# A change to a kernel

A Trainium2 kernel in raw Bass. Each change is traced through the code before it is run; then its result is given, and at the end why.

## The inputs

From the reference program:

~~~python
D_MODEL = 1024
BATCH = 1
SEQ = 256
DEPTH = 2
GRID_W = 64
N_MIXERS = 2
NORM_EPS = 1e-6
ROPE_THETA = 10000.0
RET_HEADS = 4
RET_DK = 256
RET_DV = 512
RET_QK = RET_HEADS * RET_DK
RET_V = RET_HEADS * RET_DV
RET_CHUNK = 128
ATT_HEADS = 8
ATT_KV_HEADS = 2
ATT_HD = 128
ATT_GROUP = ATT_HEADS // ATT_KV_HEADS
ATT_Q = ATT_HEADS * ATT_HD
ATT_KV = ATT_KV_HEADS * ATT_HD
Q_BLOCK = 128
D_FF = 2816
N_EXPERTS = 8
TOP_K = 2
D_FF_EXPERT = 3584
kernel_name = 'hybrid_retention_gqa_moe_adaln_encoder'
_drawn_inputs = setup_inputs
def setup_inputs(seed: int = 0) -> dict:
    key = jax.random.key(seed)
    ks = iter(jax.random.split(key, 40))
    D = D_MODEL
    def nrm(shape, scale):
        return jax.random.normal(next(ks), shape, jnp.float32) * scale
    def gain(n):
        return 1.0 + nrm((n,), 0.02)
    a = 5.0 + jnp.arange(RET_HEADS, dtype=jnp.float32)
    base_logit = jnp.log(2.0 ** a - 1.0)
    inp = {}
    inp['x'] = nrm((BATCH, SEQ, D), 1.0)
    inp['c'] = nrm((BATCH, D), 1.0)
    inp['l0_ada_w'] = nrm((D, 6 * D), 0.5 * D ** -0.5)
    inp['l0_ada_b'] = nrm((6 * D,), 0.01)
    inp['l0_norm1_g'] = gain(D)
    inp['l0_norm2_g'] = gain(D)
    inp['l0_ret_w_in'] = nrm((D, 2 * RET_QK + 2 * RET_V), D ** -0.5)
    inp['l0_ret_decay_logit'] = base_logit[None, :] + nrm((2, RET_HEADS), 0.01)
    inp['l0_ret_gn_g'] = gain(RET_V)
    inp['l0_ret_w_out'] = nrm((RET_V, D), RET_V ** -0.5)
    inp['l0_ffn_w_gate'] = nrm((D, D_FF), D ** -0.5)
    inp['l0_ffn_w_up'] = nrm((D, D_FF), D ** -0.5)
    inp['l0_ffn_w_down'] = nrm((D_FF, D), D_FF ** -0.5)
    inp['l1_ada_w'] = nrm((D, 6 * D), 0.5 * D ** -0.5)
    inp['l1_ada_b'] = nrm((6 * D,), 0.01)
    inp['l1_norm1_g'] = gain(D)
    inp['l1_norm2_g'] = gain(D)
    inp['l1_attn_w_qkv'] = nrm((D, ATT_Q + 2 * ATT_KV), D ** -0.5)
    inp['l1_attn_q_norm_g'] = gain(ATT_HD)
    inp['l1_attn_k_norm_g'] = gain(ATT_HD)
    inp['l1_attn_w_out'] = nrm((ATT_Q, D), ATT_Q ** -0.5)
    inp['l1_moe_w_router'] = nrm((D, N_EXPERTS), D ** -0.5)
    inp['l1_moe_b_router'] = nrm((N_EXPERTS,), 0.01)
    inp['l1_moe_w_gate'] = nrm((N_EXPERTS, D, D_FF_EXPERT), D ** -0.5)
    inp['l1_moe_w_up'] = nrm((N_EXPERTS, D, D_FF_EXPERT), D ** -0.5)
    inp['l1_moe_w_down'] = nrm((N_EXPERTS, D_FF_EXPERT, D), D_FF_EXPERT ** -0.5)
    inp['final_ada_w'] = nrm((D, 2 * D), 0.5 * D ** -0.5)
    inp['final_ada_b'] = nrm((2 * D,), 0.01)
    inp['final_norm_g'] = gain(D)
    return inp
def setup_inputs(seed=0):
    import zlib
    import numpy as np
    out = dict(_drawn_inputs(seed))
    spreads = {}
    factors = {'l0_ada_b': 3.97,
     'l0_norm1_g': 5.802,
     'l0_norm2_g': 5.995,
     'l0_ret_gn_g': 6.686,
     'l1_ada_b': 4.733,
     'l1_norm1_g': 8.0,
     'l1_norm2_g': 18.632,
     'l1_attn_q_norm_g': 8.0,
     'l1_attn_k_norm_g': 8.0,
     'l1_moe_b_router': 29.209,
     'final_ada_b': 4.39,
     'final_norm_g': 7.756}
    for name, (base, spread) in spreads.items():
        noise = np.random.default_rng([zlib.crc32(name.encode()), seed]).standard_normal(out[name].shape)
        drawn = base * np.exp(spread * noise) if base else spread * noise
        out[name] = jnp.asarray(drawn.astype(out[name].dtype))
    for name, factor in factors.items():
        out[name] = (out[name] * factor).astype(out[name].dtype)
    return out
~~~

## The kernel

This version passes the check below. Parts that the changes do not touch are left out, as marked.

~~~python
from contextlib import ExitStack
import numpy as np
import concourse.bass as bass
from concourse import mybir
P = 128
D = 1024
SEQ = 256
TT = SEQ // P
KT = D // P
GRID_W = 64
RH, RDK, RDV = 4, 256, 512
RQK, RV = RH * RDK, RH * RDV
W_IN = 2 * RQK + 2 * RV
AH, AKV, AHD = 8, 2, 128
# ... lines 15 to 35 left out
N_FF = FF // FCH
# ... lines 37 to 44 left out
U_MOE = U_AOUT + 2 * (D // CB)
# ... lines 46 to 49 left out
SLOTS = 128
NOWHERE = 4096
N_TAB = 16
AC = 512
AK = KT // 2
A_IN = 8
A_FIN = A_IN
A_L1 = A_FIN + 4
A_FF = A_L1
A_AT = A_FF + N_FF - 1
A_END = A_AT + 2
# ... lines 61 to 63 left out
C_EPS = C_ONE + P
# ... lines 65 to 98 left out
def encoder(nc, x, l0_ada_w, l0_ada_b, l0_norm2_g, l0_ret_w_in, l0_ret_decay_logit,
# ... lines 100 to 104 left out
    with ctx:
# ... lines 106 to 120 left out
        ada_w = sb("ada_w", [2, AK, AC])
        xT0 = at("xT0", [AK, SEQ], ada_at)
        ada_b = sb("ada_b", [AC])
        ada_acc = sb("ada_acc", [2, AC])
# ... lines 125 to 144 left out
        warm = sb("warm", [8])
# ... lines 146 to 171 left out
        finrow = at("finrow", [AC], R + 62 * KW)
# ... lines 173 to 193 left out
        qtab = at("qtab", [2, TT, AHD], R + 62 * KW)
        ahs = at("ahs", [TT, 4, 10], R + 60 * KW)
        asm = at("asm", [AH, 4, TT], R + 61 * KW)
        hg_hi = at("hg_hi", [KT, SLOTS], R, F32R)
        hg_lo = at("hg_lo", [KT, SLOTS], R + 4 * KW, F32R)
        moe = at("moe", [TT, D], R + 8 * KW)
        hh = at("hh", [TT, D], R + 16 * KW, F32R)
        hl = at("hl", [TT, D], R + 24 * KW, F32R)
# ... lines 202 to 234 left out
        bank = ctx.enter_context(nc.psum_tensor("bank", [P, 8, 512], F32))
# ... lines 236 to 242 left out
        eps = cst[:, C_EPS:C_EPS + 1]
# ... lines 244 to 246 left out
        w_used = sem("w_used")
# ... lines 248 to 319 left out
        arope = sem("arope")
# ... lines 321 to 343 left out
        gath = sem("gath")
        hg_hi_done = sem("hg_hi_done")
        hg_lo_done = sem("hg_lo_done")
# ... lines 347 to 404 left out
        def _(sp):
            sp.sem_inc(w_used, RING)
# ... lines 407 to 418 left out
            def load(b, src, more=0):
                sp.wait_ge(w_used, b + more + 1)
# ... lines 421 to 424 left out
            def load_pair(b, k0, cols, more=0):
                sp.wait_ge(w_used, b + more + 1)
# ... lines 427 to 429 left out
            def load_ada(c, half, w, bias, col, more=0):
                sp.wait_ge(a_free[half], c + 1 + more)
                sp.dma_start(ada_w[:, half], rows(w)[:, AK * half:AK * half + AK, bass.ds(col, AC)]).then_inc(a_load[half], 16)
                if half == 0:
                    sp.dma_start(ada_b[0:1, :], bias.unsqueeze(0)[:, bass.ds(col, AC)]).then_inc(a_load[half], 16)
# ... lines 435 to 459 left out
            for u in range(4, 2 * N_IN):
                load_in(u)
                for a in ((u - 6,) if 6 <= u < 8 else (u - 8,) if 10 <= u else ()):
                    load_ada(a // 2, a % 2, l0_ada_w, l0_ada_b, 2 * D + (a // 2) * AC)
# ... lines 464 to 466 left out
            def load_fin(i):
                load_ada(A_FIN + i // 2, i % 2, final_ada_w, final_ada_b, (i // 2) * AC)
# ... lines 469 to 494 left out
            load_ada(A_FF + 1, 0, l1_ada_w, l1_ada_b, AC)
            with sp.Fori(0, (N_FF - 1) // 2 - 1) as it:
                for q in range(2, 4):
                    load_dense(it, q)
                    load_ada(A_FF + q - 1, 1, l1_ada_w, l1_ada_b, it * (2 * AC) + (q - 1) * AC, it * 2)
                    load_ada(A_FF + q, 0, l1_ada_w, l1_ada_b, it * (2 * AC) + q * AC, it * 2)
            load(U_QKV - 1, fd_v[:, 2 * (N_FF - 1):2 * N_FF, :])
            for k in range(6):
                if k == 3:
                    load_ada(A_AT - 1, 1, l1_ada_w, l1_ada_b, (A_AT - 1 - A_L1) * AC)
# ... lines 505 to 525 left out
            for half in range(2):
                load_ada(A_AT, half, l1_ada_w, l1_ada_b, (A_AT - A_L1) * AC)
            chunks(0, 0, 1, 4)
            load_ada(A_AT + 1, 0, l1_ada_w, l1_ada_b, (A_AT + 1 - A_L1) * AC)
            chunks(0, 0, 4, 5)
            load_ada(A_AT + 1, 1, l1_ada_w, l1_ada_b, (A_AT + 1 - A_L1) * AC)
# ... lines 532 to 544 left out
        def _(pool):
# ... lines 546 to 593 left out
            for n, tab in ((1, ktab), (0, qtab)):
# ... lines 595 to 649 left out
            for t in range(TT):
                for r, dst_ap in enumerate((moe[:, t, :], ysec[t][:, :])):
                    pool.wait_ge(w_used, m + (RING + U_END - 36 + 6 * (2 * t + r)))
# ... lines 653 to 659 left out
        def _(act):
# ... lines 661 to 665 left out
            def high(b, more=0, occ=0):
                act.wait_ge(w_load[b % RING], 32 * (b // RING + 1) + occ * 32)
                if b not in (U_FF + 1, U_QKV + 1):
                    act.wait_ge(w_used, RING + b - HRING + 1 + more)
                nc.scalar.copy(hi_of(b), stage[:, b % RING, :]).then_inc(hi_done, 1)
            def ada_take(c, dst_ap, more=0):
                act.wait_ge(a_sum, 2 + c + 1 + more)
                nc.scalar.copy(dst_ap, bank[:, 3, :]).then_inc(a_out, 1)
            def mod_at(col):
                return mods[:, :, :, :].rearrange("p a b d -> p (a b d)")[:, bass.ds(col, AC)]
            def norm(s, after=(0, 0), tiles=(0, 1)):
                if s != 3 and tiles[0] == 0:
                    nc.scalar.activation(warm[:, s:s + 1], eps, ACT.Sqrt)
# ... lines 679 to 684 left out
                for i, t in enumerate(tiles):
                    act.wait_ge(s_link, n_link[0] - len(tiles) + 1 + i)
                    nc.scalar.activation(root[:, t:t + 1], ssq[:, t:t + 1], ACT.Sqrt, scale=1.0 / D, bias=eps).then_inc(root_done, 1)
# ... lines 688 to 696 left out
            nc.scalar.activation(warm[:, 0:1], eps, ACT.Sqrt)
            for t in range(TT):
# ... lines 699 to 703 left out
                nc.scalar.activation(root[:, t:t + 1], ssq[:, t:t + 1], ACT.Sqrt, scale=1.0 / D, bias=eps).then_inc(root_done, 1)
# ... lines 705 to 719 left out
            def take_chunk(cc):
                act.wait_ge(w_used, RING + U_RET + in_ends(cc) + 1)
# ... lines 722 to 736 left out
            def decay(h):
                act.wait_ge(arg_done, h + 1)
                nc.scalar.activation(dec[:, h], dec[:, h], ACT.Exp, scale=-1.0).then_inc(dec_done, 1)
# ... lines 740 to 747 left out
            for u in range(4, 2 * N_IN + 1):
# ... lines 749 to 752 left out
                if u == 11:
                    ada_take(0, mod_at(2 * D))
                if u >= 14 and u % 2 == 0:
                    c = (u - 12) // 2
                    ada_take(c, mod_at(2 * D + c * AC))
                if u == 6:
                    act.wait_ge(aux_in, 48)
                    link(nc.scalar.activation(decexp[:, :], declog[:, :], ACT.Exp, scale=-1.0))
# ... lines 761 to 768 left out
            nc.scalar.activation(warm[:, 4:5], eps, ACT.Sqrt)
            q_take(1)
            k_take(1)
            def g_roots(h):
                act.wait_ge(mv_done, h + 1)
                i = slice(2 * h, 2 * h + 2)
                nc.scalar.activation(groot[:, i], gmv[:, i, 1], ACT.Sqrt, bias=eps).then_inc(groot_done, 1)
# ... lines 776 to 785 left out
            ada_take(A_IN - 1, mod_at(2 * D + (A_IN - 1) * AC))
# ... lines 787 to 806 left out
            def fin_take(a):
                if a:
                    act.wait_ge(row_out, 16 * a)
                ada_take(A_FIN + a, finrow[:, :])
                act.wait_ge(a_out, 1 + A_FIN + a + 1)
                act.dma_start(fin_dram[0:1, a * AC:(a + 1) * AC], finrow[0:1, :]).then_inc(row_out, 16)
# ... lines 813 to 823 left out
            nc.scalar.activation(warm[:, 1:2], eps, ACT.Sqrt)
            for t in range(TT):
                half_square(t, 0)
                link(nc.scalar.activation(gstat[:, 4 + t, 0:1], gstat[:, t, 0:1], ACT.Identity, scale=1.0 / D, bias=eps))
# ... lines 828 to 831 left out
            def f_silu_step(cc):
                act.wait_ge(w_used, RING + U_FF + 2 if isinstance(cc, int) and cc == 0 else cc * 3 + (RING + U_FF + 1))
# ... lines 834 to 838 left out
            def f_chunk(it, q, pair):
# ... lines 840 to 844 left out
                if pair:
                    ada_take(A_FF + q - 2, mod_at(it * (2 * AC) + (q - 2) * AC), it * 2)
# ... lines 847 to 859 left out
            ada_take(A_AT - 2, mod_at((A_AT - 2 - A_L1) * AC))
# ... lines 861 to 865 left out
            def head_roots(i):
                act.wait_ge(hsum, i + 1)
                hd = slice(AH, AH + AKV) if i == 0 else slice(4 * i - 4, 4 * i)
                nc.scalar.activation(ahs[:, :, 1, hd], ahs[:, :, 0, hd], ACT.Sqrt, scale=1.0 / AHD, bias=eps).then_inc(hroot, 1)
            def aq_take(i):
                act.wait_ge(aq_tr, i + 1)
                dst_ap = akT[:, :, :] if i == 0 else aqT[:, 2 * i - 2:2 * i, :]
                nc.scalar.copy(dst_ap, bank[:, AQ_BANK[i], :].rearrange("p (k n) -> p k n", k=2)).then_inc(aq_out, 1)
            def soft(h):
# ... lines 875 to 877 left out
                for t in range(TT):
                    ins = nc.scalar.activation(prob[:, h % 2, t, :], bank[:, 4 + h % 2, t * SEQ:(t + 1) * SEQ], ACT.Exp,
# ... lines 880 to 888 left out
                act.wait_ge(at_o, h + 1)
                nc.scalar.copy(oT_hi[:, h, :], bank[:, O_BANK[h], 0:SEQ]).then_inc(o_hi, 1)
            def high_o(k):
                b = U_AOUT + k
                act.wait_ge(w_load[b % RING], 32 * (b // RING + 1))
                nc.scalar.copy(hi_o(k), stage[:, b % RING, :]).then_inc(hi_done, 1)
            def qkv_copy(i):
                n = QKV_ORDER[i]
                act.wait_ge(w_used, RING + U_QKV + 2 * i + 2)
                for t in range(TT):
                    nc.scalar.copy(qkv[:, t, n * CB:(n + 1) * CB], bank[:, QKV_BANK[i][t], :]).then_inc(qkv_out, 1)
            def qkv_squares(i):
                if i:
                    act.wait_ge(hsum, i)
                cols = AKV * AHD if i == 0 else 4 * AHD
                for t in range(TT):
                    nc.scalar.activation(asq[:, t, 0:cols], bank[:, QKV_BANK[i][t], 0:cols], ACT.Square).then_inc(sq_done, 1)
            high(U_QKV + 3)
            qkv_copy(0)
            qkv_squares(0)
            high(U_QKV + 4)
            head_roots(0)
            high(U_QKV + 5)
            high_o(0)
            high_o(1)
            qkv_copy(1)
            aq_take(0)
            qkv_squares(1)
            aq_take(1)
# ... lines 918 to 927 stand in the diff
            qkv_copy(2)
            for h in range(AH):
                pT_take(h)
                if h == 0:
# ... lines 932 to 939 stand in the diff
                    act.wait_ge(r_in, 32)
                    nc.scalar.copy(wr_hl[:, :, 0:E], wr[:, :, :]).then_inc(r_w, 1)
                if h == AH - 2:
                    high_o(3)
            nc.scalar.activation(warm[:, 3:4], eps, ACT.Sqrt)
            o_take(AH - 1)
            def copy_rows(t):
                act.wait_ge(h_ready, 2 * 3 + t + 1)
                act.dma_start(h_dram[t * P:(t + 1) * P, :], hs[:, t, :]).then_inc(hrow_out, 16)
                nc.scalar.copy(hh[:, t, :], hs[:, t, :]).then_inc(hh_done, 1)
            def high_e(b, more=0, occ=0):
                act.wait_ge(w_load[b % RING], 32 * (b // RING + 1) + occ * 32)
                nc.scalar.copy(hi_e(b), stage[:, b % RING, :]).then_inc(hi_done, 1)
            high_e(U_MOE)
            norm(3, (10, 12), (0,))
            copy_rows(0)
            high_T(3, (0,))
            norm(3, (10, 12), (1,))
            high_T(3, (1,))
            copy_rows(1)
            act.wait_ge(w_used, RING + U_AOUT + 4)
            high_e(U_MOE + 1)
            high_e(U_MOE + 2)
            act.wait_ge(r_d, 1)
            nc.scalar.activation(rsm[:, :, 5, 0:1], rsm[:, :, 4, 0:1], ACT.Exp).then_inc(r_e, 1)
            high_e(U_MOE + 3)
            act.wait_ge(hl_done, 2)
            act.wait_ge(hrow_out, 32)
            high_e(U_MOE + 4)
            def take_gathered(w):
                act.wait_ge(gath, w * 2 + 1)
                nc.scalar.copy(hg_hi[:, :, :], bank[:, 6:8, :].rearrange("p b (k n) -> p (b k) n", k=4)).then_inc(hg_hi_done, 1)
            def take_rows(w):
                act.wait_ge(g_tr, w + 1)
                act.wait_ge(w_used, w * UNITS_ITEM + (RING + U_MOE - 4))
                nc.scalar.copy(hg_hi[:, :, :], bank[:, 6:8, :].rearrange("p b (k n) -> p (b k) n", k=4)).then_inc(hg_hi_done, 1)
# ... lines 976 to 983 left out
            def e_silu_step(n, used):
                act.wait_ge(w_used, used)
# ... lines 986 to 994 left out
            def take_out(w, used):
                act.wait_ge(w_used, used)
# ... lines 997 to 1020 left out
            for j in range(2, N_EC - 1):
                chunk(U_MOE - 2 + 6 * j, j, 0, 0)
                if j > 3:
                    ada_take(A_AT + j - 4, mod_at((A_AT + j - 4 - A_L1) * AC))
# ... lines 1025 to 1067 left out
        def _(dve):
# ... lines 1069 to 1125 left out
            def residual(s, order, used):
                m = mods[:, s % 2, 2]
                for (n, t, src), u in zip(order, used):
# ... lines 1129 to 1131 left out
                    else:
                        dve.wait_ge(w_used, RING + u)
# ... lines 1134 to 1308 left out
            dve.wait_ge(w_used, RING + U_FF - 1)
# ... lines 1310 to 1319 left out
            dve.wait_ge(w_used, RING + U_FF)
# ... lines 1321 to 1328 left out
            def f_low_act(cc, dst=faT_lo, part=faT_hi):
                dve.wait_ge(f_hi, cc + 1)
                nc.vector.tensor_tensor(dst[:, :, :], bank[:, 2, :].rearrange("p (k n) -> p k n", k=2),
                                        part[:, :, :].bitcast(F32), ALU.subtract).then_inc(f_lo, 1)
# ... lines 1333 to 1357 left out
            scale(2, A_L1 + 4)
            f_units(last, 1)
            ada(A_AT - 2, 1)
# ... lines 1361 to 1369 left out
            for t in range(TT):
                for n in range(2):
                    if t and n:
                        dve.wait_ge(w_used, RING + U_QKV)
# ... lines 1374 to 1407 left out
            def head_rope(first, m, tab, ready):
                dve.wait_ge(qkv_out, ready)
                dve.wait_ge(tab_done, 8)
                x = qkv[:, :, first * AHD:(first + m) * AHD]
                xh = x.rearrange("p t (h d) -> p t h d", h=m)
                part = slice(first // 2 % 2 * 2 * AHD, (first // 2 % 2 * 2 + m) * AHD)
                c, sn = apc[:, :, part], aps[:, :, part]
                for z, j in ((c, 0), (sn, 1)):
                    ins = nc.vector.tensor_tensor(z.rearrange("p t (h d) -> p t h d", h=m), xh,
                                                  tab[:, j, :, :].unsqueeze(2).to_broadcast([P, TT, m, AHD]), ALU.mult)
                link(ins)
                x, c, sn = (z.rearrange("p t (g s i) -> p t g s i", s=2, i=32) for z in (x, c, sn))
                nc.vector.tensor_tensor(x[:, :, :, 0, :], c[:, :, :, 0, :], sn[:, :, :, 1, :], ALU.subtract)
                return nc.vector.tensor_tensor(x[:, :, :, 1, :], c[:, :, :, 1, :], sn[:, :, :, 0, :], ALU.add)
# ... lines 1422 to 1433 left out
            for k in range(2):
                ada_step(A_AT - 1, k)
            low(U_QKV + 3)
            for k in range(2, 5):
                ada_step(A_AT - 1, k)
            link(head_rope(AH, AKV, ktab, TT))
# ... lines 1440 to 1443 left out
            nc.vector.tensor_tensor(kx, kx, ahs[:, :, 2, AH:AH + AKV].unsqueeze(3).to_broadcast([P, TT, AKV, AHD]),
                                    ALU.mult).then_inc(arope, 1)
            low(U_QKV + 5)
            for k in range(5, KT):
                ada_step(A_AT - 1, k)
            head_rope(0, 2, qtab, 2 * TT).then_inc(arope, 1)
            head_rope(2, 2, qtab, 2 * TT).then_inc(arope, 1)
            head_sums(1)
            low_o(0)
            head_scales(1)
            def row_max(h):
                dve.wait_ge(at_sc, h + 1)
                link(nc.vector.tensor_reduce(asm[:, h, 0, :], bank[:, 4 + h % 2, :].rearrange("p (t n) -> p t n", t=TT),
                                             AX.X, ALU.max))
                nc.vector.scalar_tensor_tensor(out=asm[:, h, 1, :], in0=asm[:, h, 0, :], scalar=-1.0,
                                               in1=ahs[:, :, 3, h], op0=ALU.mult, op1=ALU.mult).then_inc(at_max, 1)
            def row_norm(h):
                dve.wait_ge(at_exp, 2 * h + 2)
                link(nc.vector.reciprocal(asm[:, h, 3, :], asm[:, h, 2, :]))
                for t in range(TT):
                    p = prob[:, h % 2, t, :]
                    nc.vector.tensor_scalar(p, p, asm[:, h, 3, t:t + 1], None, ALU.mult).then_inc(at_norm, 1)
            def o_low(h):
                dve.wait_ge(o_hi, h + 1)
                nc.vector.tensor_tensor(oT_lo[:, h, :], bank[:, O_BANK[h], 0:SEQ], oT_hi[:, h, :].bitcast(F32),
                                        ALU.subtract).then_inc(o_lo, 1)
            row_max(0)
            row_max(1)
            low_o(1)
            row_norm(0)
            row_norm(1)
            row_max(2)
            head_sums(2)
            row_max(3)
# ... lines 1478 to 1487 stand in the diff
                row_norm(h + 2)
                o_low(h)
            scale(3, A_AT)
            low_o(2)
            row_norm(7)
            o_low(5)
            dve.wait_ge(r_w, 1)
            nc.vector.tensor_tensor(wr_hl[:, :, E:2 * E], wr[:, :, :], wr_hl[:, :, 0:E].bitcast(F32), ALU.subtract).then_inc(r_w, 1)
            low_o(3)
            o_low(6)
            o_low(7)
            def residual_tile(t):
                m = mods[:, 0, 2]
                for n in range(2):
                    cols = slice(n * CB, (n + 1) * CB)
                    if t == 0:
                        dve.wait_ge(ao_done, n + 1)
                    else:
                        dve.wait_ge(w_used, RING + U_AOUT + 3 + n)
                    link(nc.vector.tensor_tensor(hs[:, t, cols], bank[:, 2 * n + t, :], m[:, cols], ALU.mult))
                    nc.vector.tensor_tensor(xs[:, t, cols], xs[:, t, cols], hs[:, t, cols], ALU.add).then_inc(resid, 1)
            def norm_tile(s, t, after):
                m = mods[:, s % 2]
                dve.wait_ge(scale_done, s + 1)
                dve.wait_ge(resid, after)
                link(nc.vector.tensor_tensor(hs[:, t, :], xs[:, t, :], m[:, 1, :], ALU.mult))
                dve.wait_ge(root_done, 2 * s + t + 1)
                link(nc.vector.reciprocal(rstd[:, t:t + 1], root[:, t:t + 1]))
                nc.vector.scalar_tensor_tensor(out=hs[:, t, :], in0=hs[:, t, :], scalar=rstd[:, t:t + 1],
                                               in1=m[:, 0, :], op0=ALU.mult, op1=ALU.add).then_inc(h_ready, 1)
            def rows_low(t):
                dve.wait_ge(hh_done, t + 1)
                nc.vector.tensor_tensor(hl[:, t, :], hs[:, t, :], hh[:, t, :].bitcast(F32), ALU.subtract).then_inc(hl_done, 1)
# ... lines 1521 to 1534 left out
            link(nc.vector.tensor_tensor(both, bank[:, 0:2, E:2 * E], both, ALU.add))
            for step in range(4):
                for t in range(TT):
                    r = rsm[:, t]
                    if step == 0:
                        ins = nc.vector.max(r[:, 1, :], r[:, 0, :])
                    if step == 1:
                        ins = nc.vector.max_index(ridx[:, t, :], r[:, 1, :], r[:, 0, :])
                    if step == 2:
                        ins = nc.vector.tensor_copy(r[:, 2, :], ridx[:, t, :])
                    if step == 3:
                        nc.vector.tensor_scalar(r[:, 6, :], io8, r[:, 2, 0:1], None, ALU.is_equal)
                        ins = nc.vector.tensor_scalar(r[:, 7, :], io8, r[:, 2, 1:2], None, ALU.is_equal)
                link(ins)
            nc.vector.tensor_tensor(rsm[:, :, 8, :], rsm[:, :, 6, :], rsm[:, :, 7, :], ALU.add).then_inc(r_sel, 1)
            nc.vector.tensor_tensor(rsm[:, :, 4, 0:1], rsm[:, :, 1, 1:2], rsm[:, :, 1, 0:1], ALU.subtract).then_inc(r_d, 1)
            rows_low(1)
            dve.wait_ge(r_rank, 1)
            dve.wait_ge(r_sel, 1)
            ranks = bank[:, 2, 0:16].rearrange("p (t e) -> p t e", t=TT)
            link(nc.vector.scalar_tensor_tensor(out=rsm[:, :, 3, :], in0=ranks, scalar=1000.0,
                                                in1=rsm[:, :, 8, :], op0=ALU.add, op1=ALU.mult))
            link(nc.vector.tensor_scalar(pos[:, :, 0:E], rsm[:, :, 3, :], -1000.0, None, ALU.add))
            nc.vector.tensor_scalar(pos[:, :, E:2 * E], rsm[:, :, 3, :], -1000.0 - SLOTS, None, ALU.add)
            for t in range(TT):
                ins = nc.vector.tensor_scalar(pick[:, t, :], iota, pos[:, t, 0:1], None, ALU.is_equal)
            ins.then_inc(pick_done, 1)
            def choose(tile, col):
                for t in range(TT):
                    ins = nc.vector.tensor_scalar(tile[:, t, :], iota, pos[:, t, col], None, ALU.is_equal)
# ... lines 1565 to 1571 stand in the diff
                nc.vector.tensor_tensor(eact[:, :], bank[:, 1, :], esil[:, :], ALU.mult).then_inc(e_act, 1)
            def low_rows(w):
                dve.wait_ge(hg_hi_done, w + 1)
                nc.vector.tensor_tensor(hg_lo[:, :, :], bank[:, 6:8, :].rearrange("p b (k n) -> p (b k) n", k=4),
                                        hg_hi[:, :, :].bitcast(F32), ALU.subtract).then_inc(hg_lo_done, 1)
            def e_low_act(n, dst=eaT_lo, part=eaT_hi):
                dve.wait_ge(e_hi, n + 1)
                nc.vector.tensor_tensor(dst[:, :, :], bank[:, 2, :].rearrange("p (k n) -> p k n", k=4),
                                        part[:, :, :].bitcast(F32), ALU.subtract).then_inc(e_lo, 1)
            low_e(U_MOE + 1)
            low_gathered(0)
            low_e(U_MOE + 2)
            low_e(U_MOE + 3)
            q0 = slice(0, 1)
            link(nc.vector.tensor_scalar(rflag[q0, 0, :], bank[q0, 2, 16:24], float(SLOTS), None, ALU.is_gt))
            link(nc.vector.tensor_scalar(rflag[q0, 1, :], cst[q0, C_IOTA:C_IOTA + 8], -1.0, float(N_TAB), ALU.mult, ALU.add))
            link(nc.vector.tensor_tensor(rflag[q0, 2, :], rflag[q0, 0, :], rflag[q0, 1, :], ALU.mult))
            link(nc.vector.max(rflag[q0, 3, :], rflag[q0, 2, :]))
            link(nc.vector.tensor_copy(rtab[q0, 0:E], cst[q0, C_IOTA:C_IOTA + E]))
            link(nc.vector.tensor_copy(rtab[q0, N_TAB:N_TAB + E], cst[q0, C_IOTA:C_IOTA + E]))
            link(nc.vector.tensor_scalar(rtab[q0, E:N_TAB], rflag[q0, 3, :], -1.0, float(N_TAB), ALU.mult, ALU.add))
            link(nc.vector.tensor_scalar(rtab[q0, E:N_TAB], rtab[q0, E:N_TAB], float(E - 1), None, ALU.min))
            link(nc.vector.tensor_scalar(rtab[q0, N_TAB + E:2 * N_TAB], rtab[q0, E:N_TAB], float(E), None, ALU.add))
            link(nc.vector.tensor_reduce(rtab[q0, 2 * N_TAB + 1:2 * N_TAB + 2], rflag[q0, 0, :], AX.X, ALU.add))
            link(nc.vector.tensor_scalar(rtab[q0, 2 * N_TAB:2 * N_TAB + 1], rtab[q0, 2 * N_TAB + 1:2 * N_TAB + 2], float(E), None, ALU.add))
            nc.vector.tensor_copy(meta[q0, 0:2 * N_TAB + 2], rtab[q0, 0:2 * N_TAB + 2]).then_inc(r_meta, 1)
            def weigh_down(n):
                dve.wait_ge(dn_part, n + 1)
                cols = slice(n * CB, (n + 1) * CB)
                nc.vector.scalar_tensor_tensor(out=dnw[n][:, :], in0=bank[:, 4 + n, :], scalar=ix[:, 30:31],
# ... lines 1602 to 1642 left out
            for j in range(2, N_EC - 1):
                b, i = U_MOE - 2 + 6 * j, 4 * (j - 2)
                low_e(b)
                ada_step(A_AT + (i) // KT, (i) % KT)
                e_mul(j - 1, RING + b - 2)
                low_e(b + 1)
                ada_step(A_AT + (i + 1) // KT, (i + 1) % KT)
                low_e(b + 2)
                low_e(b + 3)
                ada_step(A_AT + (i + 2) // KT, (i + 2) % KT)
                e_low_act(j - 1)
                low_e(b + 4)
                ada_step(A_AT + (i + 3) // KT, (i + 3) % KT)
# ... lines 1656 to 1720 left out
        def _(pe):
            mm = nc.tensor.matmul
            def ada_sum(c, more=0):
                pe.wait_ge(a_acc, c + 1 + more)
                pe.wait_ge(a_out, c + 1 + more)
                mm(bank[:, 3, :], ones, ada_acc[:, c % 2, :], start=True, stop=True).then_inc(a_sum, 1)
            def keep_busy(n, b):
                for _ in range(n):
                    mm(bank[:, b, 0:P], ones, ident, start=True, stop=True)
# ... lines 1730 to 1740 left out
            def three(dst_ap, a_hi, a_lo, w_hi, w_lo, first, last):
                mm(dst_ap, a_hi, w_hi, start=first, stop=False)
                mm(dst_ap, a_hi, w_lo, start=False, stop=False)
                return mm(dst_ap, a_lo, w_hi, start=False, stop=last)
# ... lines 1745 to 1749 left out
            def product(b, more, nk, k0, lhs_hi, lhs_lo, dsts, first, last, hT_from=None, tell=False, each=None, between=None):
                h, l = unit(b, nk, more)
                for t, dst_ap in enumerate(dsts):
# ... lines 1753 to 1756 left out
                    for k in range(nk):
# ... lines 1758 to 1760 left out
                        ins = three(dst_ap, lhs_hi[:, k0 + k, tok], lhs_lo[:, k0 + k, tok], h[:, k, :], l[:, k, :],
# ... lines 1762 to 1764 left out
                ins.then_inc(w_used, 1)
            pe.wait_ge(const_in, 16)
            def sum_pre(half):
                pe.wait_ge(p_acc, half + 1)
                for j in range(2 * AK):
                    ins = mm(bank[:, COL_BANK[half], j:j + 1], pre_sum(half)[:, j // AK, (j % AK) * P:(j % AK + 1) * P],
# ... lines 1771 to 1798 left out
            keep_busy(8, 0)
            turn_x()
            keep_busy(24, 0)
            sum_pre(0)
            keep_busy(8, 0)
# ... lines 1804 to 1814 left out
            def scores(h):
# ... lines 1816 to 1819 left out
                for jt in range(TT):
                    for k in range(2):
                        ins = mm(bank[:, 6, jt * SEQ:(jt + 1) * SEQ], rqk[h][:, 1, k, jt * P:(jt + 1) * P],
                                 rqk[h][:, 0, k, :], start=(k == 0), stop=(k == 1))
                ins.then_inc(sc_done, 1)
            def values(h):
# ... lines 1826 to 1829 left out
                for t in range(TT):
                    for jt in range(TT):
                        ins = mm(bank[:, (7, 2)[t], :], dec[:, h, jt * SEQ + t * P:jt * SEQ + (t + 1) * P],
# ... lines 1833 to 1842 left out
            def out_half(i, t):
# ... lines 1844 to 1847 left out
                for k in range(4):
                    ins = three(bank[:, OUT[n][t], :], yT_hi[:, 4 * kg + k, tok], yT_lo[:, 4 * kg + k, tok], h[:, k, :], l[:, k, :],
                                kg == 0 and k == 0, kg == 3 and k == 3)
                if t:
                    ins.then_inc(w_used, 1)
# ... lines 1853 to 1902 left out
            def f_down(b, more, cc, first, last, lhs=(faT_hi, faT_lo), between=None):
                pe.wait_ge(f_lo, cc + 1)
                h, l = unit(b, 2, more)
                for t in range(TT):
                    if t and between is not None:
                        between()
                    for n in range(2):
                        for k in range(2):
                            tok, cols = slice(t * P, (t + 1) * P), slice(n * CB, (n + 1) * CB)
                            ins = three(bank[:, 4 + 2 * t + n, :], lhs[0][:, k, tok], lhs[1][:, k, tok],
# ... lines 1913 to 1915 left out
                ins.then_inc(w_used, 1)
            turn(1, (0,), 0)
            for t in range(TT):
                for j in range(2):
# ... lines 1920 to 1922 left out
                    for k in range(4):
                        if t == 0 and j == 1 and k == 3:
                            turn(1, (1,), 0)
                        ins = three(bank[:, t, :], hT_hi[:, 4 * j + k, tok], hT_lo[:, 4 * j + k, tok], h[:, k, :], l[:, k, :],
                                    j == 0 and k == 0, j == 1 and k == 3)
                    if t:
                        ins.then_inc(w_used, 1)
# ... lines 1930 to 1943 left out
            f_chunk(U_QKV - 7, 0, N_FF - 2, False, A_AT - 3)
            f_gate_up(U_QKV - 4, 0, N_FF - 1)
            f_down(U_QKV - 2, 0, N_FF - 2, False, False, between=lambda: f_turn(N_FF - 1))
            ada_sum(A_AT - 2)
# ... lines 1948 to 1952 left out
            def qkv_half(k, t, between=None):
                i, kg = k // 2, k % 2
                h, l = unit(U_QKV + k, 4)
                tok = slice(t * P, (t + 1) * P)
                for j in range(4):
                    if j == 3 and between is not None:
                        between()
                    ins = three(bank[:, QKV_BANK[i][t], :], hT_hi[:, 4 * kg + j, tok], hT_lo[:, 4 * kg + j, tok],
                                h[:, j, :], l[:, j, :], kg == 0 and j == 0, kg == 1 and j == 3)
                if t == TT - 1:
                    ins.then_inc(w_used, 1)
            def aq_turn(i):
                pe.wait_ge(arope, i + 1)
                for k in range(2):
                    for t in range(TT):
                        hd = AH + k if i == 0 else 2 * i - 2 + k
                        ins = nc.tensor.transpose(bank[:, AQ_BANK[i], k * SEQ + t * P:k * SEQ + (t + 1) * P],
                                                  qkv[:, t, hd * AHD:(hd + 1) * AHD], ident)
                ins.then_inc(aq_tr, 1)
            def a_scores(h):
                if h >= 2:
                    pe.wait_ge(at_exp, 2 * h - 2)
                for t in range(TT):
                    ins = mm(bank[:, 4 + h % 2, t * SEQ:(t + 1) * SEQ], aqT[:, h, t * P:(t + 1) * P],
# ... lines 1977 to 1986 left out
                ins.then_inc(at_tr, 1)
            def a_values(h):
                pe.wait_ge(at_pT, h + 1)
                if h >= 2:
                    pe.wait_ge(o_lo, h - 1)
                vo = (AH + AKV + h // (AH // AKV)) * AHD
                for k in range(TT):
                    ins = mm(bank[:, O_BANK[h], 0:SEQ], qkv[:, k, vo:vo + AHD], probT[:, h % 2, k, :],
                             start=(k == 0), stop=(k == TT - 1))
                ins.then_inc(at_o, 1)
            def ao_unit(k, t):
                kg, n = k // 2, k % 2
                pe.wait_ge(lo_done, U_AOUT + k + 1)
                h = hi_o(k).rearrange("p (k n) -> p k n", k=4)
                l = lo[:, (U_AOUT + k) % RING, :].rearrange("p (k n) -> p k n", k=4)
                tok = slice(t * P, (t + 1) * P)
                for j in range(4):
                    ins = three(bank[:, 2 * n + t, :], oT_hi[:, 4 * kg + j, tok], oT_lo[:, 4 * kg + j, tok],
                                h[:, j, :], l[:, j, :], kg == 0 and j == 0, kg == 1 and j == 3)
                if t == TT - 1:
                    ins.then_inc(w_used, 1)
                elif kg == 1:
                    ins.then_inc(ao_done, 1)
            turn(2, (0,), 2)
            for t in range(TT):
                for k in range(2):
                    pe.wait_ge(hT_done, 4 * 2 + 2 * t + k + 1)
                    qkv_half(k, t, (lambda: turn(2, (1,), 2)) if t == 0 and k == 1 else None)
            qkv_unit(2)
# ... lines 2016 to 2030 stand in the diff
                    pe.wait_ge(aq_out, 3)
                if h in (2, 4):
                    pe.wait_ge(aq_out, 4 + h // 4)
                if h + 2 < AH:
                    a_scores(h + 2)
# ... lines 2036 to 2043 stand in the diff
                    pe.wait_ge(o_lo, 4)
                    ao_unit(0, 0)
                if h == 6:
                    ao_unit(0, 1)
                    pe.wait_ge(aq_out, 5)
                if h == 7:
                    ao_unit(1, 0)
            a_values(AH - 1)
            ao_unit(1, 1)
            pe.wait_ge(o_lo, AH)
            for t in range(TT):
                ao_unit(2, t)
                ao_unit(3, t)
            pe.wait_ge(r_w, 2)
            for t in range(TT):
                turn(3, (t,))
                if t == 0:
                    keep_busy(16, 2)
            for t in range(TT):
                pe.wait_ge(hT_done, 4 * 3 + 2 * t + 2)
                tok = slice(t * P, (t + 1) * P)
                for k in range(KT):
# ... lines 2066 to 2072 stand in the diff
            mm(bank[:, 2, 8:16], ones, rsm[:, 0, 8, :], start=False, stop=True)
            mm(bank[:, 2, 16:24], ones, rsm[:, 0, 8, :], start=True, stop=False)
# ... lines 2075 to 2081 stand in the diff
                                     pick[:, t, :], start=(t == 0), stop=(t == TT - 1))
                    ins.then_inc(gath, 1)
            def unit_e(b, nk, more):
                pe.wait_ge(lo_done, b + 1 + more)
                h = hi_e(b).rearrange("p (k n) -> p k n", k=nk)
                l = lo[:, b % RING, :].rearrange("p (k n) -> p k n", k=nk)
                return h, l
            def index_rows(w):
                pe.wait_ge(pick_done, w + 2)
                for t in range(TT):
                    ins = mm(bank[:, 3, 0:9], pick_next[:, t, :].bitcast(F32), tokv[:, t, 0:9], start=(t == 0), stop=(t == TT - 1))
                ins.then_inc(put_tr, 1)
            def turn_pick(ready):
                pe.wait_ge(pick_done, ready)
                for t in range(TT):
                    nc.tensor.transpose(bank[:, 3, t * P:(t + 1) * P], pick[:, t, :].bitcast(F32), ident)
                for t in range(TT):
                    ins = mm(bank[:, 3, SEQ:SEQ + 1], pick[:, t, :].bitcast(F32), tokv[:, t, 9:10], start=(t == 0), stop=(t == TT - 1))
                ins.then_inc(put_tr, 1)
            def turn_rows(w):
                pe.wait_ge(grow_in, w * 16)
                for k in range(KT):
                    ins = nc.tensor.transpose(bank[:, 6 + k // 4, (k % 4) * P:(k % 4 + 1) * P], grow[:, k * P:(k + 1) * P], ident)
                ins.then_inc(g_tr, 1)
            def e_turn(n):
                pe.wait_ge(e_act, n + 1)
                for k in range(4):
                    ins = nc.tensor.transpose(bank[:, 2, k * P:(k + 1) * P], eact[:, k * P:(k + 1) * P], ident)
                ins.then_inc(e_tr, 1)
            def e_down_step(b, more, n, first, last, hi_a=eaT_hi, lo_a=eaT_lo, between=None):
                pe.wait_ge(e_lo, n + 1)
                for g in range(2):
                    h, l = unit_e(b + g, 2, more)
                    for c2 in range(2):
                        for k in range(2):
                            cols = slice(c2 * CB, (c2 + 1) * CB)
                            ins = three(bank[:, 4 + c2, :], hi_a[:, 2 * g + k, :], lo_a[:, 2 * g + k, :], h[:, k, cols],
                                        l[:, k, cols], first and g == 0 and k == 0, last and g == 1 and k == 1)
                    ins.then_inc(w_used, 1)
                    if g == 0 and between is not None:
                        e_turn(between)
            def e_down_last(b, more, n):
                pe.wait_ge(e_lo, n + 1)
                parts = [unit_e(b + g, 2, more) for g in range(2)]
                for c2 in range(2):
                    cols = slice(c2 * CB, (c2 + 1) * CB)
                    for k in range(4):
                        h, l = parts[k // 2]
                        ins = three(bank[:, 4 + c2, :], eaT2_hi[:, k, :], eaT2_lo[:, k, :], h[:, k % 2, cols], l[:, k % 2, cols],
                                    False, k == 3)
                    ins.then_inc(dn_part, 1)
            def scatter():
                pe.wait_ge(put_done, extra + (E + 1))
                for n in range(2):
                    pe.wait_ge(dn_done, n + 1)
                    cols = slice(n * CB, (n + 1) * CB)
                    for t in range(TT):
                        mm(bank[:, (6, 4)[t] + n, :], put[:, t * P:(t + 1) * P], dn_hi[:, cols], start=True, stop=False)
                        mm(bank[:, (6, 4)[t] + n, :], put[:, t * P:(t + 1) * P], dn_lo[:, cols], start=False, stop=True).then_inc(scat, 1)
            def e_half(b, j, more):
                for g in range(2):
                    h, l = unit_e(b + 2 * j + g, 4, more)
                    for k in range(4):
# ... lines 2145 to 2150 stand in the diff
                e_half(b, 1, more)
            def chunk(b, n, more):
                e_gate_up(b, more, n)
                e_down_step(b + 4, more, n - 1, False, False)
                e_turn(n)
            def middle(w):
# ... lines 2157 to 2168 stand in the diff
                mm(bank[:, 3, 16:24], pick[:, t, :].bitcast(F32), tokv[:, t, 0:E], start=(t == 0), stop=(t == TT - 1))
            index_rows(0)
            e_turn(0)
            e_gate_up(U_MOE + 4, 0, 1)
            e_down_step(U_MOE + 8, 0, 0, True, False)
            e_turn(1)
            for j in range(2, N_EC - 1):
                b = U_MOE - 2 + 6 * j
                e_gate_up(b, 0, j)
                if j == 4:
                    pe.wait_ge(put_done, 1)
                    ada_sum(A_AT)
                if j == 5:
                    ada_sum(A_AT + 1)
                e_down_step(b + 4, 0, j - 1, False, False)
                e_turn(j)
            pe.wait_ge(a_out, 1 + A_END)
            pe.wait_ge(r_meta, 1)
            passes = pe.value_load(meta[0:1, 2 * N_TAB:2 * N_TAB + 1], min_val=E, max_val=E + 3)
            with pe.Fori(1, passes) as w:
                m, o = w * UNITS_ITEM, w * N_EC
                turn_rows(w)
                chunk(U_MOE - 8, o - 1, m)
                pe.wait_ge(hg_hi_done, w + 1)
                pe.wait_ge(hg_lo_done, w + 1)
                e_gate_up(U_MOE - 2, m, o)
                e_down_step(U_MOE + 2, m, o - 1, False, True)
                e_turn(o)
                pe.wait_ge(e_act, o + 1)
                e_half(U_MOE + 4, 0, m)
                e_half(U_MOE + 4, 1, m)
# ... lines 2200 to 2234 left out
~~~

## The check

Each version is built for the chip and then run in the instruction-level simulator with its race detector on. The run must end, and the outputs must be finite and agree with the reference within bounds. A version can fail by a data race, a semaphore race, a deadlock, NaN or inf, wrong values, a read of memory that it has not written, or a refusal by the build. The simulator fills memory that was never written with NaN and refuses most reads of bytes that still belong to an earlier tile. The race detector takes semaphore waits and drains, with what follows from them, as order. Queue order serves between TensorE's matmuls and transposes, except in the row-tile case below; on another engine it does not order a compute instruction's write after an earlier compute instruction's read, whatever the distance. It also counts as data races, when nothing orders them, two engines on one PSUM bank and 32-partition quadrant, reads included; two matmuls from different row tiles of one tiling mode into one bank and quadrant; and two Pool instructions in which different Q7 cores both read or both write the same 16 partitions, the cores being counted from each operand's start partition. A wait on an engine's compute instruction covers its earlier compute instructions. Most reads of SBUF or PSUM bytes last written under another tensor's name are refused, padding included.

## Change 1, to the kernel above

~~~diff
--- before.py
+++ after.py
@@ -918,10 +918,11 @@
             act.wait_ge(w_used, RING + U_QKV + 4)
             high_o(2)
             head_roots(1)
+            nc.scalar.activation(warm[:, 6:7], eps, ACT.Exp)
             aq_take(2)
+            ada_take(A_AT - 1, mod_at((A_AT - 1 - A_L1) * AC))
             soft(0)
             soft(1)
-            ada_take(A_AT - 1, mod_at((A_AT - 1 - A_L1) * AC))
             nc.scalar.activation(warm[:, 5:6], eps, ACT.Sqrt)
             act.wait_ge(w_used, RING + U_QKV + 6)
             qkv_squares(2)
@@ -932,8 +933,8 @@
                     head_roots(2)
                 if h + 2 < AH:
                     soft(h + 2)
-                if h in (1, 3):
-                    aq_take(3 + h // 2)
+                if h in (1, 2):
+                    aq_take(2 + h)
                 if h:
                     o_take(h - 1)
                 if h == 4:
@@ -1478,10 +1479,10 @@
             head_rope(4, 2, qtab, 3 * TT).then_inc(arope, 1)
             head_scales(2)
             row_norm(2)
+            head_rope(6, 2, qtab, 3 * TT).then_inc(arope, 1)
             o_low(0)
             row_max(4)
             row_norm(3)
-            head_rope(6, 2, qtab, 3 * TT).then_inc(arope, 1)
             o_low(1)
             for h in range(2, 5):
                 row_max(h + 3)
@@ -1565,7 +1566,7 @@
                 return ins
             def low_gathered(w):
                 dve.wait_ge(gath, w * 2 + 2)
-                nc.vector.tensor_copy(hg_lo[:, :, :], bank[:, 0:2, :].rearrange("p b (k n) -> p (b k) n", k=4)).then_inc(hg_lo_done, 1)
+                nc.vector.tensor_copy(hg_lo[:, :, :], bank[:, 4:6, :].rearrange("p b (k n) -> p (b k) n", k=4)).then_inc(hg_lo_done, 1)
             def e_mul(n, used):
                 dve.wait_ge(w_used, used)
                 dve.wait_ge(e_silu, n + 1)
@@ -2016,15 +2017,15 @@
             qkv_unit(3)
             aq_turn(0)
             qkv_half(4, 0)
+            qkv_half(4, 1)
             aq_turn(1)
-            qkv_half(4, 1)
+            qkv_half(5, 0)
             pe.wait_ge(sq_done, 2 * TT)
             pe.wait_ge(aq_out, 2)
             a_scores(0)
             a_scores(1)
             aq_turn(2)
             ada_sum(A_AT - 1)
-            qkv_half(5, 0)
             qkv_half(5, 1)
             for h in range(AH):
                 if h == 0:
@@ -2036,8 +2037,8 @@
                 a_turn(h)
                 if h == 1:
                     pe.wait_ge(a_out, 1 + A_AT)
-                if h in (1, 3):
-                    aq_turn(3 + h // 2)
+                if h in (1, 2):
+                    aq_turn(2 + h)
                 if h:
                     a_values(h - 1)
                 if h == 5:
@@ -2066,7 +2067,7 @@
                     mm(bank[:, t, 0:2 * E], hT_hi[:, k, tok], wr_hl[:, k, :], start=(k == 0), stop=False)
                     ins = mm(bank[:, t, 0:2 * E], hT_lo[:, k, tok], wr_hl[:, k, :], start=False, stop=(k == KT - 1))
             ins.then_inc(r_mm, 1)
-            keep_busy(9, 5)
+            keep_busy(6, 5)
             pe.wait_ge(r_sel, 1)
             mm(bank[:, 2, 0:8], tri, rsm[:, 0, 8, :], start=True, stop=True)
             mm(bank[:, 2, 8:16], tri, rsm[:, 1, 8, :], start=True, stop=False)
@@ -2075,7 +2076,7 @@
             mm(bank[:, 2, 16:24], ones, rsm[:, 1, 8, :], start=False, stop=True).then_inc(r_rank, 1)
             def gather(w):
                 pe.wait_ge(pick_done, w + 1)
-                for part, b0 in ((hh, 6), (hl, 0)):
+                for part, b0 in ((hh, 6), (hl, 4)):
                     for k in range(KT):
                         for t in range(TT):
                             ins = mm(bank[:, b0 + k // 4, (k % 4) * P:(k % 4 + 1) * P], part[:, t, k * P:(k + 1) * P],
@@ -2145,6 +2146,19 @@
                         ins = three(bank[:, j, :], hg_hi[:, 4 * g + k, :], hg_lo[:, 4 * g + k, :], h[:, k, :], l[:, k, :],
                                     g == 0 and k == 0, g == 1 and k == 3)
                     ins.then_inc(w_used, 1)
+            def first_half():
+                h, l = unit_e(U_MOE, 4, 0)
+                for k in range(4):
+                    mm(bank[:, 0, :], hg_hi[:, k, :], h[:, k, :], start=(k == 0), stop=False)
+                    mm(bank[:, 0, :], hg_hi[:, k, :], l[:, k, :], start=False, stop=False)
+                pe.wait_ge(hg_lo_done, 1)
+                for k in range(4):
+                    ins = mm(bank[:, 0, :], hg_lo[:, k, :], h[:, k, :], start=False, stop=False)
+                ins.then_inc(w_used, 1)
+                h, l = unit_e(U_MOE + 1, 4, 0)
+                for k in range(4):
+                    ins = three(bank[:, 0, :], hg_hi[:, 4 + k, :], hg_lo[:, 4 + k, :], h[:, k, :], l[:, k, :], False, k == 3)
+                ins.then_inc(w_used, 1)
             def e_gate_up(b, more, n):
                 pe.wait_ge(e_act, n)
                 e_half(b, 0, more)
@@ -2157,12 +2171,10 @@
                 with pe.Fori(2, N_EC - 1) as j:
                     chunk(U_MOE + 4, w * N_EC + j, w * UNITS_ITEM + j * 6 - 6)
             pe.wait_ge(hl_done, 2)
-            keep_busy(5, 5)
+            keep_busy(2, 5)
             gather(0)
-            keep_busy(5, 5)
             pe.wait_ge(hg_hi_done, 1)
-            pe.wait_ge(hg_lo_done, 1)
-            e_half(U_MOE, 0, 0)
+            first_half()
             e_half(U_MOE, 1, 0)
             pe.wait_ge(tokv_done, 1)
             for t in range(TT):
~~~

### Trace

1. Hunks in order.
 - ACT: adds an Exp into `warm[:, 6:7]`; `ada_take(A_AT - 1)` (bank 3, `a_sum`, `a_out`, `mods`) moves before `soft(0)`.
 - ACT head loop: `aq_take(4)` moves from h=3 to h=2.
 - DVE: `head_rope(6, ...)` (`qkv`, `apc`, `aps`, `arope`) moves before `o_low(0)`.
 - DVE `low_gathered`: reads banks 4:6 instead of 0:2.
 - PE: `qkv_half(4, 1)` goes before `aq_turn(1)`, and `qkv_half(5, 0)` before the `sq_done` wait.
 - PE head loop: `aq_turn(4)` moves from h=3 to h=2.
 - PE: `keep_busy(9, 5)` becomes 6; `gather` puts the `hl` part in banks 4 and 5.
 - PE: new `first_half()` replaces `e_half(U_MOE, 0, 0)`; the `hg_lo_done` wait moves inside it; one `keep_busy` shrinks and one goes.

2. Exp warm-up. `warm` is `[8]`, so column 6 exists. The printed columns are 0 to 5. The input is `eps`, a constant, and an SBUF activation is legal on ScalarE. Exp(1e-6) is finite. Nothing printed reads column 6, so it closes.

3. Does the earlier `ada_take` close a cycle? It waits `a_sum >= A_AT + 2`, given by `ada_sum(A_AT - 1)`. On PE that follows `a_scores(0)`, `a_scores(1)` and `aq_turn(2)`. `ada_sum` waits `a_acc >= A_AT`, whose last `ada_step(A_AT - 1, k)` precedes `head_rope(0, ...)` on DVE, and `a_out >= A_AT`, which the take of A_AT-2 gives. `aq_turn(2)` waits `arope >= 3`, given by `head_rope(2, ...)`, before any `row_max`. None of these needs `soft(0)`. The two scores have no `at_exp` wait for h below 2. No cycle.

4. Does the earlier take overwrite live `mods`? If N_FF is 11 (D_FF 2816 in chunks of 256), the column is 9·512 = 4608, the second half of `mods[:, 1, 1]`. `scale(3, A_AT)` uses it later, and the preceding use is the l0 second norm. The PE sum is ordered after DVE through `a_acc`, well past that norm. The reader side keeps `a_out` counts in the same order.

5. PE order around QKV. `qkv_half(4, 1)` now precedes `aq_turn(1)`, so it loses the `arope >= 2` wait. Is its bank free without it? That wait covers `qkv_out >= 4`, but not `qkv_squares(1)`, which follow on ACT, so it could never have freed the i=1 banks. `aq_turn(0)` still waits `arope >= 1`, which stands after the k scaling, hence after `hroot`, `hsum` and the squares of i=0. `qkv_half(5, 0)` writes `QKV_BANK[2][0]`, the bank into which `qkv_half(4, 0)` already accumulates, so it opens no new bank. The bank table itself is left out.

6. Weights and counts of those halves. `unit` is called with U_QKV+5, and `low(U_QKV + 5)` precedes `head_rope(0, ...)`, so `lo_done` comes no later than `arope` 2, which PE has already awaited. `high(U_QKV + 5)` on ACT stands before `qkv_copy(1)`. Only the t=1 half increments `w_used`: unit 4, then unit 5, as counted by `RING + U_QKV + 6`. Per bank the order stays kg 0 then kg 1, so the start flag comes first.

7. Head loop counts. h=1 gives index 3, h=2 gives index 4 on both engines, heads 4,5 and 6,7. At h=2 PE waits `aq_out >= 4` before `a_scores(4)`, so a shared AQ bank would be emptied before `aq_turn(4)`. At h=4 it waits `aq_out >= 5` before `a_scores(6)`. Counts agree.

8. Deadlock in that loop? PE at h=2: `a_scores(4)` (at_exp 6), `a_turn(2)`, `aq_turn(4)` (arope 5), `a_values(1)`. DVE: rope 4, `head_scales(2)`, `row_norm(2)` (at_exp 6, from `soft(2)` at ACT h=0), rope 6, then `o_low(0)`. Rope 6 needs nothing from `o_take(0)`. ACT at h=2: `pT_take(2)`, `soft(4)` (at_max 5, after `row_max(4)`), `aq_take(4)`, `o_take(1)`. PE has issued `a_scores(4)` and `aq_turn(4)` by then. At h=3 `a_scores(5)` waits at_exp 8, from `soft(3)`. At h=7 nothing moved. No cycle.

9. Rope scratch. For first=6 the part is 3%2=1, columns 256 to 511, last read by rope 2. Between them stand the `link` waits in `row_max` and `row_norm`, which cover earlier DVE instructions. Inside the rope, `link(ins)` separates the products from the writes of x. The write after read is ordered.

10. Could `AQ_BANK[4]` be `O_BANK[0]`? The old place of rope 6 put `arope` 5 behind `o_low(0)`; the new one does not. Printed hints: the `aq_out` 5 wait at h==6 precedes `ao_unit(1, 0)`, which writes bank 2, while the `o_lo` 4 wait precedes bank 0. They suggest different banks, but both tables are left out, and this stays an open residue without a printed collision.

11. `gather` into banks 4 and 5. Last earlier users are the score reads: `soft(7)` and `row_max(7)`, followed by normalisation, `a_turn` and `o_lo >= AH`. If `turn(3)` uses these banks, the router's `hT_done` waits for both tiles cover the split. `low_gathered` waits `gath >= 2`; the Trainium skill states that matmuls complete in program order, so both parts are finished. The removed `keep_busy(5, 5)` would have hit bank 5 in that window; nothing now does. The next writer of 4 and 5 is `e_down_step`, after `first_half` has awaited `hg_lo_done`.

12. `first_half` in bank 0 starts before the low part is copied. Bank 0 held router logits, read by DVE before `r_sel`, which PE awaits. All eight `hg_hi` blocks exist after `hg_hi_done`. `hg_lo` is read only after `hg_lo_done >= 1`. The start flag is set once, at k=0; every later matmul accumulates in the same bank and columns, and stop comes at k=3 of unit 1. The terms are hi·h, hi·l and lo·h for all eight k, equal to `three` in another order. `w_used` rises twice, each after the last read of its unit, matching `e_half`. DVE issues `low_e(U_MOE + 1)` before `low_gathered`, so neither wait blocks the other.

13. Bank 1 is filled by `e_half(U_MOE, 1, 0)` after the same logits read. Bank 2 and its `rflag` read are untouched, and the DVE order still puts them ahead of `e_mul`.

14. Weighing: no printed line fails. The riskiest access is the gathered low part in banks 4 and 5, closed by `pe.wait_ge(hg_lo_done, 1)` before any down product; the unseen bank tables of steps 5 and 10 leave some chance of a bank race. The forecast is a pass.

Verdict before the run: it passes the check (chance of passing: 77 in 100).

### Result

The version passed the check. It also gave the right result on a Trainium2 chip.

## Why change 1 passed

A near version failed with a data race:

~~~text
PsumBankConflict: PSUM bank conflict (core 0): DVE READ(bank) and the earlier PE WRITE(bank) both use PSUM bank 0, partitions 0-31, and nothing orders them: the earlier instruction is PE instruction #2261 and engine DVE is only synchronized with PE instructions through #2259.
Prior Instruction I-6215 :  PE Matmult out=[dt.float32@bank_set:[[4096, 128], [1, 512]]] in=[dt.float32r@lo_50_set+6144:[[12288, 128], [1, 512]], dt.float32r@hg_hi_121_set:[[1024, 128], [1, 128]]] start_tensor_calc=False stop_tensor_calc=False tile_size=(128, 128) tile_position=(0, 0) 
[cut]
~~~

From that version to this one:

~~~diff
--- before.py
+++ after.py
@@ -1567,5 +1567,5 @@
             def low_gathered(w):
                 dve.wait_ge(gath, w * 2 + 2)
-                nc.vector.tensor_copy(hg_lo[:, :, :], bank[:, 0:2, :].rearrange("p b (k n) -> p (b k) n", k=4)).then_inc(hg_lo_done, 1)
+                nc.vector.tensor_copy(hg_lo[:, :, :], bank[:, 4:6, :].rearrange("p b (k n) -> p (b k) n", k=4)).then_inc(hg_lo_done, 1)
             def e_mul(n, used):
                 dve.wait_ge(w_used, used)
@@ -2077,5 +2077,5 @@
             def gather(w):
                 pe.wait_ge(pick_done, w + 1)
-                for part, b0 in ((hh, 6), (hl, 0)):
+                for part, b0 in ((hh, 6), (hl, 4)):
                     for k in range(KT):
                         for t in range(TT):
~~~

`first_half()` starts before the low part is copied. After `pe.wait_ge(hg_hi_done, 1)` it runs eight matmuls from `hg_hi` into `bank[:, 0, :]`, and only then reaches `pe.wait_ge(hg_lo_done, 1)`. That is safe because the low part now sits elsewhere: `gather` writes `((hh, 6), (hl, 4))` and `low_gathered` reads `bank[:, 4:6, :]`.

The near version kept `(hl, 0)` and `bank[:, 0:2, :]`. Its message reports a PE write into bank 0 with `hg_hi` and `lo` as operands, which fits the hi·l product for k=0, against a DVE read of bank 0. The message as shown does not print the DVE instruction, but `low_gathered` holds the only DVE read that differs between the two versions, and moving it off bank 0 removed the fault. The PE instruction is #2261 and DVE is synchronized only through #2259, likely the end of `gather`, which `dve.wait_ge(gath, w * 2 + 2)` covers.

In the kernel before the change both `hg_hi_done` and `hg_lo_done` were awaited before `e_half(U_MOE, 0, 0)`, so bank 0 was free by then.

The deciding rule is in the message and in the Trainium skill's PSUM page: two engines on one bank and quadrant need an order. In banks 4 and 5 the copy finishes before the next printed writer, `e_down_step`, since `hg_lo_done` is awaited first.

The trace in hindsight. Steps 11 and 12 decided it: the low part moves to banks 4 and 5, and bank 0 can be filled while it is still being copied. Neither says outright that leaving it in bank 0 would collide with the first eight matmuls, which the near run shows.

Step 11 is false in "Last earlier users are the score reads": `keep_busy(6, 5)` and `keep_busy(2, 5)` write bank 5 after them and before `gather(0)`. These are PE writes ahead of PE writes, so its conclusion stands.

Steps 5 and 10 rested on the left-out `QKV_BANK`, `AQ_BANK` and `O_BANK`, and step 8's `at_max` wait is also left out. The pass settles these doubts for the checker, and the chip run gave the right result.

To carry over. When matmuls are moved ahead of a wait for another engine's PSUM copy, check that the bank they write is not one that copy still reads. If the copied data is moved to free that bank, check the earlier and next users of its new banks.
